# A change to a kernel

A Trainium2 kernel in raw Bass. Each change is traced through the code before it is run; then its result is given, and at the end why.

## The inputs

From the reference program:

~~~python
D_MODEL = 1024
BATCH = 1
SEQ = 1024
DEPTH = 1
DEC_BATCH = 1
DEC_SEQ = 64
PAST_LEN = 2048
CHUNK = 64
SB_HEADS = 16
SB_HEAD_DIM = 64
SB_WIDTH = SB_HEADS * SB_HEAD_DIM
SB_BLOCK = 128
GM_GROUPS = 8
GM_GROUP_DIM = 128
GM_WIDTH = GM_GROUPS * GM_GROUP_DIM
GM_CHUNK = 128
D_FF = 2816
CONV_WIDTH = 3
EPS = 1e-6
IN_WIDTH = 2 * GM_WIDTH + 3 * SB_WIDTH
kernel_name = "hybrid_stream_gmlp_stickbreak_convffn"
_drawn_inputs = setup_inputs
def setup_inputs(seed: int = 0) -> dict:
    key = jax.random.key(seed)
    ks = jax.random.split(key, 32)
    f32 = jnp.float32
    def nrm(k, shape, scale):
        return jax.random.normal(k, shape, f32) * scale
    def gain(k, shape):
        return 1.0 + 0.02 * jax.random.normal(k, shape, f32)
    L = DEPTH
    return {
        "x_prompt": nrm(ks[0], (BATCH, SEQ, D_MODEL), 1.0),
        "x_sample": nrm(ks[1], (DEC_BATCH, DEC_SEQ, D_MODEL), 1.0),
        "cache_sb_k": nrm(ks[2], (L, DEC_BATCH, PAST_LEN, SB_HEADS, SB_HEAD_DIM), 1.0),
        "cache_sb_v": nrm(ks[3], (L, DEC_BATCH, PAST_LEN, SB_HEADS, SB_HEAD_DIM), 1.0),
        "state_ffn_conv": nrm(ks[4], (L, DEC_BATCH, CONV_WIDTH - 1, 2 * D_FF), 1.0),
        "g_pre_mix": gain(ks[5], (L, D_MODEL)),
        "w_in": nrm(ks[6], (L, D_MODEL, IN_WIDTH), D_MODEL ** -0.5),
        "ln_v_g": gain(ks[7], (L, GM_WIDTH)),
        "ln_v_b": nrm(ks[8], (L, GM_WIDTH), 0.02),
        "w_s": nrm(ks[9], (L, GM_GROUPS, GM_CHUNK, GM_CHUNK), 0.5 * GM_CHUNK ** -0.5),
        "b_s": gain(ks[10], (L, GM_GROUPS, GM_CHUNK)),
        "w_gate": nrm(ks[11], (L, D_MODEL, 2 * D_MODEL), D_MODEL ** -0.5),
        "b_gate": nrm(ks[12], (L, 2 * D_MODEL), 0.01),
        "w_branch_a": nrm(ks[13], (L, GM_WIDTH, D_MODEL), GM_WIDTH ** -0.5),
        "w_branch_b": nrm(ks[14], (L, SB_WIDTH, D_MODEL), SB_WIDTH ** -0.5),
        "w_o": nrm(ks[15], (L, D_MODEL, D_MODEL), D_MODEL ** -0.5),
        "g_post_mix": gain(ks[16], (L, D_MODEL)),
        "g_pre_ffn": gain(ks[17], (L, D_MODEL)),
        "w_up": nrm(ks[18], (L, D_MODEL, 2 * D_FF), D_MODEL ** -0.5),
        "w_conv": nrm(ks[19], (L, CONV_WIDTH, 2 * D_FF), CONV_WIDTH ** -0.5),
        "b_conv": nrm(ks[20], (L, 2 * D_FF), 0.02),
        "w_down": nrm(ks[21], (L, D_FF, D_MODEL), D_FF ** -0.5),
        "g_post_ffn": gain(ks[22], (L, D_MODEL)),
    }
def setup_inputs(seed=0):
    import zlib
    import numpy as np
    out = dict(_drawn_inputs(seed))
    spreads = {}
    factors = {'ln_v_g': 22.955,
     'ln_v_b': 24.162,
     'b_s': 5.163,
     'b_gate': 8.0,
     'g_post_mix': 3.481,
     'g_pre_ffn': 2.776,
     'b_conv': 3.462,
     'g_post_ffn': 49.63,
     'cache_sb_k': 3.872}
    for name, (base, spread) in spreads.items():
        noise = np.random.default_rng([zlib.crc32(name.encode()), seed]).standard_normal(out[name].shape)
        drawn = base * np.exp(spread * noise) if base else spread * noise
        out[name] = __import__('jax').numpy.asarray(drawn.astype(out[name].dtype))
    for name, factor in factors.items():
        out[name] = (out[name] * factor).astype(out[name].dtype)
    return out
~~~

## The kernel

This version passes the check below. Parts that the changes do not touch are left out, as marked.

~~~python
from contextlib import ExitStack
import concourse.bass as bass
from concourse import mybir
from concourse.alu_op_type import AluOpType as ALU
ACT = mybir.ActivationFunctionType
F32 = mybir.dt.float32
F32R = mybir.dt.float32r
I32 = mybir.dt.int32
P = 128
D = 1024
KT = D // P
SEQ, DEC, PAST = 1024, 64, 2048
HEADS, DH = 16, 64
# ... lines 14 to 26 left out
SCALE = DH ** -0.5
# ... lines 28 to 34 left out
        self.nc, self.at, self.end = nc, start, start + size
# ... lines 36 to 61 left out
class Weights:
# ... lines 63 to 73 left out
    def start_pool(self, pool, ahead=0):
        pool.sem_inc(self.split, self.CREDIT + 2 * ahead)
    def start_ahead(self, sp):
        for sem in self.raw_ready:
            sp.sem_inc(sem, 16)
# ... lines 79 to 81 left out
    def split_one(self, pool, n, uses, slot, parity):
        pool.wait_ge(self.raw_ready[parity], (uses + 1) * 16)
        hold(pool, self.passed)
        self.nc.gpsimd.tensor_scalar(self.hi[:, slot, :], self.raw[:, parity, :], 1.0, 0.0,
                                     ALU.mult, ALU.add).then_inc(self.split, 1)
# ... lines 87 to 91 left out
def hold(eng, passed):
    eng.sem_inc(passed)
def three_passes(nc, out, stat_hi, stat_lo, mov_hi, mov_lo, first, last):
    nc.tensor.matmul(out, stat_hi, mov_lo, start=first, stop=False)
    nc.tensor.matmul(out, stat_hi, mov_hi, start=False, stop=False)
    return nc.tensor.matmul(out, stat_lo, mov_hi, start=False, stop=last)
def rsqrt_steps(nc, chain, v, y, t, scale):
    vec = nc.vector
    chain.step(vec.tensor_scalar(v, v, scale, EPS, ALU.mult, ALU.add))
    chain.step(vec.tensor_scalar(t.bitcast(I32), v.bitcast(I32), 1, None, ALU.logical_shift_right))
    chain.step(vec.tensor_scalar(y.bitcast(I32), t.bitcast(I32), -1.0, RSQRT_MAGIC, ALU.mult, ALU.add))
    for _ in range(3):
        chain.step(vec.scalar_tensor_tensor(out=t, in0=y, scalar=-0.5, in1=y, op0=ALU.mult, op1=ALU.mult))
        chain.step(vec.tensor_tensor(t, t, v, ALU.mult))
        chain.step(vec.scalar_tensor_tensor(out=y, in0=t, scalar=1.5, in1=y, op0=ALU.add, op1=ALU.mult))
# ... lines 107 to 109 left out
        last = eng.memset(a[:, :, GAP + SEQ:SCOL].bitcast(F32), 0.0)
# ... lines 111 to 113 left out
def build_layer(nc, a, o):
# ... lines 115 to 122 left out
    par = small("par", [P, 512])
# ... lines 124 to 139 left out
    phase_project(nc, a, o, ident, par, hT, v_tok, u_dram, q_dram, r1, region, rf + v_bytes, f_size - v_bytes)
    phase_gating(nc, a, o, ident, par, v_tok, yaT, u_dram, rf + v_bytes, f_size - v_bytes)
    phase_gates(nc, a, par, hT, yaT, ta_dram, gb_dram, rf, f_size)
# ... lines 143 to 148 left out
    phase_ffn(nc, a, o, ident, par, mgT, x2_dram, ffn_ring, ffn_place.at, r0, region, rf, f_size)
def phase_project(nc, a, o, ident, par, hT, v_tok, u_dram, q_dram, r1, r1_size, rf, rf_size):
    w_in = a["w_in"][0].rearrange("(k p) c -> p k c", p=P)
    with ExitStack() as ctx:
# ... lines 153 to 172 left out
        with nc.Block() as block:
# ... lines 174 to 197 left out
            def _(pe):
                pe.sem_inc(s("proj_ready"), 2 * TILES)
# ... lines 200 to 229 left out
            def _(act):
                act.sem_inc(s("proj_free"), 3)
                for b in range(3):
                    act.sem_inc(s(f"stage_free{b}"), 16)
# ... lines 234 to 245 left out
                def hi(m):
                    act.wait_ge(s("h_turned"), m + 1)
                    nc.scalar.activation(hT[0][:, :, col(m):col(m) + rows(m)], psA[:, m % 2, :, 0:rows(m)],
                                         ACT.Copy).then_inc(s("hT_hi"), 1)
# ... lines 250 to 258 left out
                def empty(first, func, where):
                    with act.Fori(0, 2) as c:
                        for m in range(TILES):
                            n = c * TILES + (first * 2 * TILES + m)
# ... lines 263 to 268 left out
                            use = (first - (first > 1)) * 6 + m // 3
# ... lines 270 to 283 left out
                empty(2, ACT.Copy, rows_of(q_dram))
                empty(3, ACT.Copy, out_rows(o["new_sb_k_prompt"], o["new_sb_k_sample"]))
                empty(4, ACT.Copy, out_rows(o["new_sb_v_prompt"], o["new_sb_v_sample"]))
# ... lines 287 to 292 left out
            def _(dve):
# ... lines 294 to 296 left out
                nc.vector.sem_inc(s("ss_zero"), 1)
# ... lines 298 to 318 left out
                nc.vector.tensor_copy(par[:], psP[:]).then_inc(s("par_copied"), 1)
# ... lines 320 to 329 left out
                for m in range(TILES):
# ... lines 331 to 333 left out
                    nc.vector.scalar_tensor_tensor(out=v_tok[0:r, m, :], in0=v_tok[0:r, m, :], scalar=rstd[0:r, m:m + 1],
                                                   in1=lnb[0:r, :], op0=ALU.mult, op1=ALU.add).then_inc(s("v_normed"), 1)
def phase_gating(nc, a, o, ident, par, v_tok, yaT, u_dram, rf, rf_size):
    YA = 3
    LAG = 2
    with ExitStack() as ctx:
# ... lines 340 to 347 left out
        with nc.Block() as block:
# ... lines 349 to 394 left out
            def _(act):
                act.wait_ge(s("ws_turned"), 1)
                nc.scalar.activation(wsT[:], psT[:, 0], ACT.Copy).then_inc(s("wsT_ready"), 1)
                for m in range(TILES):
                    act.wait_ge(s("ya_turned"), m + 1)
                    nc.scalar.activation(yaT[0][:, :, col(m):col(m) + rows(m)], psT[:, m % 2, :, 0:rows(m)],
                                         ACT.Copy).then_inc(s("yaT_hi"), 1)
            @block.vector
            def _(dve):
# ... lines 404 to 409 left out
                for m in range(TILES):
# ... lines 411 to 414 left out
                    bias = par[0:r, PAR["b_s"]:PAR["b_s"] + GROUPS].unsqueeze(2).to_broadcast([r, GROUPS, P])
                    nc.vector.tensor_tensor(ya[0:r, m % YA, :].rearrange("p (g c) -> p g c", g=GROUPS),
                                            psM[0:r, m % 2, :].rearrange("p (g c) -> p g c", g=GROUPS), bias,
                                            ALU.add).then_inc(s("biased"), 1)
# ... lines 419 to 432 left out
def phase_gates(nc, a, par, hT, yaT, ta_dram, gb_dram, rf, rf_size):
    w_gate = a["w_gate"][0].rearrange("(k p) c -> p k c", p=P)
    w_a = a["w_branch_a"][0].rearrange("(k p) c -> p k c", p=P)
    with ExitStack() as ctx:
# ... lines 437 to 442 left out
        with nc.Block() as block:
# ... lines 444 to 458 left out
            def _(pe):
                pe.sem_inc(s("product"), 6)
                with pe.Fori(0, KT // 2) as i:
                    for n in range(6):
                        ring.ready(pe, i * 6 + n)
                        pe.wait_ge(s("ps_free"), i * 6 + n + 1)
                        last = feature_product(nc, pe, ps[:, n % 2], ring, n, yaT if n % 3 == 2 else hT)
                        last.then_inc(s("product"), 1)
            @block.scalar
            def _(act):
                act.sem_inc(s("ta_stored"), 16)
                act.sem_inc(s("gb_stored"), 16)
                with act.Fori(0, KT // 2) as i:
                    for u in range(2):
                        act.wait_ge(s("product"), i * 6 + (3 * u + 7))
                        act.wait_ge(s("ta_stored"), (i * 2 + (u + 1)) * 16)
                        nc.scalar.activation(by_chunks(ga[:, :]), ps[:, (3 * u) % 2, 0:NCH, 0:CH], ACT.Sigmoid,
                                             bias=par[:, bass.ds(i * 2 + (PAR["b_gate"] + u), 1)]).then_inc(s("gate"), 1)
                        act.wait_ge(s("product"), i * 6 + (3 * u + 8))
                        act.wait_ge(s("gb_stored"), (i * 2 + (u + 1)) * 16)
                        nc.scalar.activation(by_chunks(gb[:, :]), ps[:, (3 * u + 1) % 2, 0:NCH, 0:CH], ACT.Sigmoid,
                                             bias=par[:, bass.ds(i * 2 + (PAR["b_gate"] + KT + u), 1)]).then_inc(s("gate"), 1)
                        act.wait_ge(s("gate"), i * 4 + (2 * u + 2))
                        act.dma_start(gb_dram[bass.ds(i * 2 + u, 1), :, :].rearrange("o p c -> (o p) c"), gb[:, :]).then_inc(s("gb_stored"), 16)
                        act.wait_ge(s("ta_ready"), i * 2 + (u + 1))
                        act.dma_start(ta_dram[bass.ds(i * 2 + u, 1), :, :].rearrange("o p c -> (o p) c"), ga[:, :]).then_inc(s("ta_stored"), 16)
                act.wait_ge(s("ta_stored"), 16 * (KT + 1))
                act.wait_ge(s("gb_stored"), 16 * (KT + 1))
            @block.vector
            def _(dve):
                dve.sem_inc(s("ps_free"), 2)
                with dve.Fori(0, KT // 2) as i:
                    for u in range(2):
                        dve.wait_ge(s("gate"), i * 4 + (2 * u + 1))
                        nc.vector.sem_inc(s("ps_free"), 1)
                        dve.wait_ge(s("gate"), i * 4 + (2 * u + 2))
                        nc.vector.sem_inc(s("ps_free"), 1)
                        dve.wait_ge(s("product"), i * 6 + (3 * u + 9))
                        nc.vector.tensor_tensor(by_chunks(ga[:, :]), ps[:, (3 * u + 2) % 2, 0:NCH, 0:CH],
                                                by_chunks(ga[:, :]), ALU.mult).then_inc(s("ta_ready"), 1)
                        dve.wait_ge(s("ta_ready"), i * 2 + (u + 1))
                        nc.vector.sem_inc(s("ps_free"), 1)
def phase_prompt_attention(nc, o, ident, ybT, q_dram, start, size):
    QT = SEQ // P
    STEPS = 2 * QT
    SCAN_LAG, WEIGH_LAG, TURN_LAG, AV_LAG = 1, 2, 3, 4
    ORDER = (0,1,3,5,7,6,4,2)
    k_rows = o["new_sb_k_prompt"][0, 0].rearrange("(n p) h d -> p n (h d)", p=P)
    v_rows = o["new_sb_v_prompt"][0, 0].rearrange("(n p) h d -> p n (h d)", p=P)
    q_rows = q_dram[0:SEQ, :].rearrange("(n p) c -> p n c", p=P)
    half = KT // 2
    with ExitStack() as ctx:
        s = Sems(nc, ctx, "p4")
        f = Place(nc, start, size)
        raw_k = f("p4_raw_k", [P, QT, P])
        raw_q = f("p4_raw_q", [P, QT, P])
        raw_v = f("p4_raw_v", [P, QT, P])
        twice = f("p4_twice", [P, 2, QT, 2, DH])
        kT_hi = f("p4_kT_hi", [P, 2, SEQ], F32R)
        kT_lo = f("p4_kT_lo", [P, 2, SEQ], F32R)
        qT = f("p4_qT", [P, 2, SEQ], F32R)
        v2 = f("p4_v", [P, 2, QT, 2, DH], F32R)
        nb = f("p4_one_minus_beta", [P, 4, SEQ])
# ... lines 522 to 529 stand in the diff
        psY = ctx.enter_context(nc.psum_tensor("p4_psY", [P, 512], F32))
        psP = ctx.enter_context(nc.psum_tensor("p4_psP", [P, 4, P], F32))
        def groups_before(u):
            return sum(1 if ORDER[x % QT] < 4 else 2 for x in range(u))
        NG = groups_before(STEPS)
        def lagged(u, lag):
            return (u - lag) % STEPS, (u - lag) < 0
        def bodies(eng, body, tail):
            body(0, True, False)
            with eng.Fori(1, PAIRS - 1) as p:
                body(p, False, False)
            body(PAIRS - 1, False, True)
            tail()
        def prep_piece(u):
            if 3 <= u < 7:
                return u - 3, 1
            if 11 <= u < 15:
                return u - 11, 0
            return None
        with nc.Block() as block:
            @block.sync
            def _(sp):
                def load(p, after):
                    c = bass.ds(p * P, P)
                    if after is not None:
                        sp.wait_ge(s("doubled"), after * 4 + 4)
                        sp.wait_ge(s("v_split"), after * 4 + 4)
                    sp.dma_start(raw_k[:], k_rows[:, :, c]).then_inc(s("raw_k"), 16)
                    sp.dma_start(raw_q[:], q_rows[:, :, c]).then_inc(s("raw_q"), 16)
                    sp.dma_start(raw_v[:], v_rows[:, :, c]).then_inc(s("raw_v"), 16)
                load(0, None)
                with sp.Fori(1, PAIRS) as p:
                    load(p, p - 1)
            @block.tensor
            def _(pe):
                def turn_piece(h, piece, parity):
                    which, g = piece // 2, piece % 2
                    pe.wait_ge(s("doubled"), h * 2 + (which + 1))
                    pe.wait_ge(s("prep_lo"), h * 4 + (piece + 1))
                    for t in range(4):
                        last = nc.tensor.transpose(psP[:, t, :], twice[:, which, 4 * g + t].rearrange("p a d -> p (a d)"),
                                                   ident[:, :])
                    last.then_inc(s("prep_turned"), 1)
                def z(p, u):
                    i, par = ORDER[u % QT], u // QT
                    h = p * 2 + par
                    pe.wait_ge(s("prep_lo"), h * 4 + 5)
                    pe.wait_ge(s("beta"), p * STEPS + (u + 1))
                    keys = (i + 1) * P
                    for c in range(0, keys, 512):
                        n = max(min(512, keys - c), 256)
                        stat = qT[:, par, i * P:(i + 1) * P]
                        nc.tensor.matmul(psZ[:, u % 2, c:c + n], stat, kT_lo[:, par, c:c + n], start=True, stop=False)
                        last = nc.tensor.matmul(psZ[:, u % 2, c:c + n], stat, kT_hi[:, par, c:c + n], start=False, stop=True)
                    last.then_inc(s("z"), 1)
                def turn(p, u):
                    i = ORDER[u % QT]
                    pe.wait_ge(s("weights"), p * STEPS + (u + 3))
                    g0 = groups_before(u)
                    for g in range((i + 4) // 4):
                        pe.wait_ge(s("aT_lo"), p * NG + (g0 + g + 1))
                        for t in range(4 * g, min(4 * g + 4, i + 1)):
                            last = nc.tensor.transpose(psT[:, (g0 + g) % 2, t % 4, :], wt[:, u % 8, t * P:(t + 1) * P],
                                                       ident[:, :])
                        last.then_inc(s("turned"), 1)
                def av(p, u):
                    i, par = ORDER[u % QT], u // QT
# ... lines 597 to 606 stand in the diff
                        z(p, u)
                        v, old = lagged(u, TURN_LAG)
                        if not (old and first):
                            turn(p - 1 if old else p, v)
                        piece = prep_piece(u)
                        if piece and not (last and piece[1] == 0):
                            turn_piece(p * 2 + (1 if piece[1] else 2), *piece)
                        v, old = lagged(u, AV_LAG)
                        if not (old and first):
                            av(p - 1 if old else p, v)
                def tail():
                    for u in range(STEPS - AV_LAG, STEPS):
                        if u + AV_LAG - TURN_LAG < STEPS:
                            turn(PAIRS - 1, u + AV_LAG - TURN_LAG)
                        av(PAIRS - 1, u)
                pe.sem_inc(s("av"), 2)
                for piece in range(4):
                    turn_piece(0, piece, 0)
                bodies(pe, body, tail)
            @block.scalar
            def _(act):
                def prep_hi(h, piece, par):
                    which, g = piece // 2, piece % 2
                    act.wait_ge(s("prep_turned"), h * 4 + (piece + 1))
                    dst = (qT if which else kT_hi)[:, par, 512 * g:512 * g + 512]
                    nc.scalar.activation(dst, psP[:].rearrange("p t c -> p (t c)"), ACT.Copy).then_inc(s("prep_hi"), 1)
                def sigmoids(p, u):
                    n = (ORDER[u % QT] + 1) * P
                    act.wait_ge(s("z"), p * STEPS + (u + 1))
                    act.wait_ge(s("scanned"), p * STEPS + (u + 1))
                    nc.scalar.activation(nb[:, u % 4, 0:n], psZ[:, u % 2, 0:n], ACT.Sigmoid, scale=-SCALE).then_inc(s("nb"), 1)
                    nc.scalar.activation(wt[:, u % 8, 0:n], psZ[:, u % 2, 0:n], ACT.Sigmoid, scale=SCALE).then_inc(s("beta"), 1)
                def split_hi(p, u):
                    i = ORDER[u % QT]
                    g0 = groups_before(u)
                    act.wait_ge(s("av"), p * STEPS + (u + 1))
                    for g in range((i + 4) // 4):
                        n = min(4, i + 1 - 4 * g)
# ... lines 645 to 655 stand in the diff
                    for u in range(STEPS):
                        sigmoids(p, u)
                        v, old = lagged(u, TURN_LAG)
                        if not (old and first):
                            split_hi(p - 1 if old else p, v)
                        piece = prep_piece(u)
                        if piece and not (last and piece[1] == 0):
# ... lines 663 to 669 stand in the diff
                    q = PAIRS - 1
# ... lines 671 to 677 stand in the diff
                    prep_hi(0, piece, 0)
                bodies(act, body, tail)
            @block.gpsimd
            def _(pool):
                def split_v_hi(p, par, after):
                    pool.wait_ge(s("raw_v"), p * 16 + 16)
                    if after is not None:
                        pool.wait_ge(s("av"), after + 2)
                        hold(pool, s("pool_passed"))
                    nc.gpsimd.tensor_scalar(v2[:, par, :, 0, :], raw_v[:, :, par * DH:(par + 1) * DH], 1.0, 0.0,
                                            ALU.mult, ALU.add).then_inc(s("v_split"), 1)
                def split_v_lo(h, par):
                    pool.wait_ge(s("v_split"), h * 2 + 1)
                    nc.gpsimd.tensor_tensor(v2[:, par, :, 1, :], raw_v[:, :, par * DH:(par + 1) * DH], v2[:, par, :, 0, :].bitcast(F32),
                                            ALU.subtract).then_inc(s("v_split"), 1)
                def masks(p, u):
                    d = slice(ORDER[u % QT] * P, (ORDER[u % QT] + 1) * P)
                    pool.wait_ge(s("nb"), p * STEPS + (u + 1))
                    hold(pool, s("pool_passed"))
                    nc.gpsimd.affine_select(out=nb[:, u % 4, d], in_=nb[:, u % 4, d], compare_op=ALU.is_gt, fill=1.0,
                                            base=0, pattern=[[-1, P]], channel_multiplier=1).then_inc(s("nb_masked"), 1)
                    pool.wait_ge(s("beta"), p * STEPS + (u + 3))
                    hold(pool, s("pool_passed"))
                    nc.gpsimd.affine_select(out=wt[:, u % 8, d], in_=wt[:, u % 8, d], compare_op=ALU.is_gt, fill=0.0,
                                            base=0, pattern=[[-1, P]], channel_multiplier=1).then_inc(s("beta_masked"), 1)
                def weigh(p, u):
                    n = (ORDER[u % QT] + 1) * P
                    pool.wait_ge(s("scanned"), p * STEPS + (u + 5))
                    pool.wait_ge(s("beta_masked"), p * STEPS + (u + 1))
                    nc.gpsimd.tensor_tensor(wt[:, u % 8, 0:n - 1], wt[:, u % 8, 0:n - 1], rest[:, u % 2, 1:n],
                                            ALU.mult).then_inc(s("weights"), 1)
                def body(p, first, last):
                    for u in range(STEPS):
                        v, old = lagged(u, WEIGH_LAG)
                        if not (old and first):
                            weigh(p - 1 if old else p, v)
                        masks(p, u)
                        if u == AV_LAG + 1:
                            split_v_hi(p, 1, p * STEPS)
                        if u == AV_LAG + 2:
                            split_v_lo(p * 2 + 1, 1)
                        if u == QT + AV_LAG + 1 and not last:
                            split_v_hi(p + 1, 0, p * STEPS + QT)
                        if u == QT + AV_LAG + 2 and not last:
                            split_v_lo(p * 2 + 2, 0)
                def tail():
                    for u in range(STEPS - WEIGH_LAG, STEPS):
                        weigh(PAIRS - 1, u)
                pool.sem_inc(s("weights"), 2)
                split_v_hi(0, 0, None)
                split_v_lo(0, 0)
                bodies(pool, body, tail)
            @block.vector
            def _(dve):
                def double(h, p, which, par, first=False):
                    dve.wait_ge(s("raw_q" if which else "raw_k"), p * 16 + 16)
                    if not first:
                        dve.wait_ge(s("prep_turned"), h * 4 - 4 + (2 * which + 2))
                    src = (raw_q if which else raw_k)[:, :, par * DH:(par + 1) * DH]
                    nc.vector.tensor_copy(twice[:, which], src.unsqueeze(2).to_broadcast([P, QT, 2, DH])).then_inc(s("doubled"), 1)
                def prep_lo(h, piece, par):
                    which, g = piece // 2, piece % 2
                    dve.wait_ge(s("prep_hi"), h * 4 + (piece + 1))
                    c = slice(512 * g, 512 * g + 512)
                    flat = psP[:].rearrange("p t c -> p (t c)")
                    if which:
                        nc.vector.tensor_tensor(qT[64:128, par, c], flat[64:128, :], qT[64:128, par, c].bitcast(F32),
                                                ALU.subtract).then_inc(s("prep_lo"), 1)
                    else:
                        nc.vector.tensor_tensor(kT_lo[:, par, c], flat, kT_hi[:, par, c].bitcast(F32),
                                                ALU.subtract).then_inc(s("prep_lo"), 1)
                def scan(p, u):
                    n = (ORDER[u % QT] + 1) * P
                    dve.wait_ge(s("nb_masked"), p * STEPS + (u + 1))
                    dve.wait_ge(s("weights"), p * STEPS + (u + 1))
                    src = nb[:, u % 4, n - 1::-1]
                    nc.vector.tensor_tensor_scan(rest[:, u % 2, n - 1::-1], src, src, 1.0, ALU.mult,
                                                 ALU.bypass).then_inc(s("scanned"), 1)
                def split_lo(p, u):
                    i, g0 = ORDER[u % QT], groups_before(u)
                    for g in range((i + 4) // 4):
                        n = min(4, i + 1 - 4 * g)
                        dve.wait_ge(s("aT_hi"), p * NG + (g0 + g + 1))
                        t = slice(4 * g, 4 * g + n)
                        nc.vector.tensor_tensor(aT[:, u % 2, t, 1, :], psT[:, (g0 + g) % 2, 0:n, :],
                                                aT[:, u % 2, t, 0, :].bitcast(F32), ALU.subtract).then_inc(s("aT_lo"), 1)
# ... lines 764 to 776 stand in the diff
                    nc.vector.tensor_tensor(ybT[1][:, pair, GAP:GAP + SEQ].rearrange("p o c -> p (o c)"), yb[:, :],
                                            ybT[0][:, pair, GAP:GAP + SEQ].rearrange("p o c -> p (o c)").bitcast(F32),
                                            ALU.subtract).then_inc(s("yb_lo"), 1)
                def body(p, first, last):
                    for u in range(STEPS):
                        v, old = lagged(u, SCAN_LAG)
                        if not (old and first):
                            scan(p - 1 if old else p, v)
                        v, old = lagged(u, TURN_LAG)
                        if not (old and first):
                            split_lo(p - 1 if old else p, v)
                        if u in (1, 2):
                            double(p * 2 + 1, p, u - 1, 1)
                        if u in (9, 10) and not last:
                            double(p * 2 + 2, p + 1, u - 9, 0)
                        piece = prep_piece(u)
                        if piece and not (last and piece[1] == 0):
                            prep_lo(p * 2 + (1 if piece[1] else 2), *piece)
                        v, old = lagged(u, AV_LAG)
                        if not (old and first):
                            y_sum(p - 1 if old else p, v, v == 0 and not first)
                            if v == STEPS - 1:
                                y_lo(p - 1)
                def tail():
                    q = PAIRS - 1
                    for u in range(STEPS - SCAN_LAG, STEPS):
                        scan(q, u)
                    for u in range(STEPS - AV_LAG, STEPS):
                        if u + AV_LAG - TURN_LAG < STEPS:
                            split_lo(q, u + AV_LAG - TURN_LAG)
                        y_sum(q, u, False)
                    y_lo(q)
# ... lines 809 to 815 stand in the diff
                for piece in range(4):
                    prep_lo(0, piece, 0)
                bodies(dve, body, tail)
def phase_sample_attention(nc, a, o, ident, ybT, q_dram, start, size):
    KEYS = PAST + DEC
    TK = PAST // P + 1
    GR = [(0, 4), (4, 8), (8, 12), (12, 16), (16, 17)]
    G = len(GR)
    ITEMS = [("A", 0), ("A", 1), ("K", 0), ("A", 2), ("K", 1), ("A", 3), ("K", 2), ("A", 4), ("K", 3), ("K", 4)]
    BANKS = 3
    ZG = [(0, 1024, (512, 512)), (1024, 800, (512, 288)), (1824, 288, (288,))]
    caches = [(a["cache_sb_k"][0, 0].rearrange("(n p) h d -> p n (h d)", p=P),
               o["new_sb_k_sample"][0, 0].rearrange("t h d -> t (h d)")),
              (a["cache_sb_v"][0, 0].rearrange("(n p) h d -> p n (h d)", p=P),
               o["new_sb_v_sample"][0, 0].rearrange("t h d -> t (h d)"))]
    with ExitStack() as ctx:
        s = Sems(nc, ctx, "p5")
        f = Place(nc, start, size)
        raw_k = f("p5_raw_k", [P, 2, TK, P])
        raw_v = f("p5_raw_v", [P, TK, P])
        raw_q = f("p5_raw_q", [64, 2, P])
        q_hi = f("p5_q_hi", [P, P], F32R)
        q_lo = f("p5_q_lo", [P, P], F32R)
        kT_hi = f("p5_kT_hi", [P, KEYS], F32R)
        kT_lo = f("p5_kT_lo", [P, KEYS], F32R)
        v2 = f("p5_v", [P, 2, TK, 2, P], F32R)
        nb = f("p5_one_minus_beta", [P, KEYS])
        rest = f("p5_rest", [P, KEYS])
        wt = f("p5_weights", [P, 2, KEYS])
        aT = f("p5_aT", [P, TK, 2, P], F32R)
        seen = f("p5_seen", [P, 2, DEC])
        ytmp = f("p5_ytmp", [P, P])
        yb = f("p5_yb", [P, DEC])
        psZ = ctx.enter_context(nc.psum_tensor("p5_psZ", [P, 2, 1024], F32))
        psR = ctx.enter_context(nc.psum_tensor("p5_psR", [P, BANKS, 4, P], F32))
        psY = ctx.enter_context(nc.psum_tensor("p5_psY", [P, 512], F32))
        QCOL = P
        def bodies(eng, step):
            step(-1, 1)
            step(0, 0)
            with eng.Fori(0, 3) as i:
                step(i * 2 + 1, 1)
                step(i * 2 + 2, 0)
            step(PAIRS - 1, 1)
            step(PAIRS, 0)
        def fixed(t):
            return isinstance(t, int)
        def has_z(t):
            return not fixed(t) or 0 <= t < PAIRS
        def has(t, kind):
            pair = t + 1 if kind == "K" else t - 1 if fixed(t) else 0
            return not fixed(t) or 0 <= pair < PAIRS
        def count(t, kind, g):
            return t * G + (G + g + 1) if kind == "K" else t * G + (g + 1 - G)
        with nc.Block() as block:
            @block.sync
            def _(sp):
                def load(t, b, n):
                    c = bass.ds(t * P, P)
                    dst, sem = ((raw_k[:, b], f"raw_k{b}"), (raw_v, "raw_v"))[n]
# ... lines 876 to 894 left out
            def _(pe):
# ... lines 896 to 935 left out
                def av(t, b):
# ... lines 937 to 941 left out
                    for k in range(TK):
                        r = P if k < TK - 1 else DEC
                        for part in (1, 0):
                            last = nc.tensor.matmul(psY[:, 0:256], v2[0:r, 1 - b, k, part, :],
                                                    aT[0:r, k].rearrange("p a q -> p (a q)"),
                                                    start=(k == 0 and part == 1), stop=(k == TK - 1 and part == 0))
                    last.then_inc(s("av"), 1)
                def step(t, b):
# ... lines 950 to 960 left out
                    av(t, b)
                pe.sem_inc(s("av"), 2)
                bodies(pe, step)
            @block.scalar
            def _(act):
                def item(t, b, i):
# ... lines 967 to 971 left out
                    if kind == "K":
                        c0, c1 = k0 * P, min(k1 * P, KEYS)
                        last = nc.scalar.activation(kT_hi[:, c0:c1], psR[:, i % BANKS].rearrange("p t c -> p (t c)")[:, 0:c1 - c0], ACT.Copy)
                        if g == G - 1:
                            for h in (slice(0, 64), slice(64, 128)):
                                last = nc.scalar.activation(q_hi[h, h], psR[h, i % BANKS, 1, 0:DEC], ACT.Copy)
                    else:
                        r = P if k0 < TK - 1 else DEC
                        if g == 0:
                            act.wait_ge(s("av"), t + 1)
                        last = nc.scalar.activation(aT[0:r, k0:k1, 0, :], psR[0:r, i % BANKS, 0:k1 - k0, :], ACT.Copy)
# ... lines 983 to 993 left out
                def step(t, b):
# ... lines 995 to 1001 left out
                    if has(t, "A"):
                        act.wait_ge(s("av"), t + 2)
                        nc.scalar.activation(ytmp[:], psY[:, P:2 * P], ACT.Copy).then_inc(s("y_low"), 1)
                        act.wait_ge(s("y_sum"), t * 2 + 2)
                        nc.scalar.activation(ybT[0][:, bass.ds(t - 1, 1), SCOL:COLS].rearrange("p o c -> p (o c)"), yb[:],
                                             ACT.Copy).then_inc(s("yb_hi"), 1)
                act.wait_ge(s("cleared"), 1)
                act.sem_inc(s("beta"), 2)
                bodies(act, step)
            @block.gpsimd
            def _(pool):
# ... lines 1013 to 1025 left out
                link(nc.gpsimd.tensor_tensor(first_half, first_half, second_half, ALU.add))
                link(nc.gpsimd.tensor_scalar(second_half, first_half, -1.0, 1.0, ALU.mult, ALU.add))
                pool.sem_inc(s("v_split"), 2)
                with pool.Fori(0, PAIRS // 2) as i:
                    for b in range(2):
                        t = i * 2 + b
                        pool.wait_ge(s("raw_v"), t * 32 + 32)
                        pool.wait_ge(s("av"), t + 1)
                        hold(pool, s("pool_passed"))
                        for part in range(2):
                            if part:
                                pool.wait_ge(s("v_split"), t * 2 + 3)
                            for k, r in ((slice(0, TK - 1), P), (slice(TK - 1, TK), DEC)):
                                if part:
                                    last = nc.gpsimd.tensor_tensor(v2[0:r, b, k, 1, :], raw_v[0:r, k, :],
                                                                   v2[0:r, b, k, 0, :].bitcast(F32), ALU.subtract)
                                else:
                                    last = nc.gpsimd.tensor_scalar(v2[0:r, b, k, 0, :], raw_v[0:r, k, :], 1.0, 0.0,
                                                                   ALU.mult, ALU.add)
                            last.then_inc(s("v_split"), 1)
            @block.vector
            def _(dve):
                def item(t, b, i):
# ... lines 1049 to 1060 left out
                    else:
                        r = P if k0 < TK - 1 else DEC
                        last = nc.vector.tensor_tensor(aT[0:r, k0:k1, 1, :], psR[0:r, i % BANKS, 0:k1 - k0, :],
                                                       aT[0:r, k0:k1, 0, :].bitcast(F32), ALU.subtract)
# ... lines 1065 to 1079 left out
                def step(t, b):
# ... lines 1081 to 1088 left out
                    if has(t, "A"):
                        dve.wait_ge(s("y_low"), t)
                        for h in (slice(0, 64), slice(64, 128)):
                            nc.vector.tensor_tensor(yb[h, :], psY[h, h], ytmp[h, h], ALU.add).then_inc(s("y_sum"), 1)
                        dve.wait_ge(s("yb_hi"), t)
                        nc.vector.tensor_tensor(ybT[1][:, bass.ds(t - 1, 1), SCOL:COLS].rearrange("p o c -> p (o c)"), yb[:],
# ... lines 1095 to 1097 left out
                dve.sem_inc(s("scanned"), 1)
                dve.sem_inc(s("weights"), 1)
                dve.sem_inc(s("A_lo"), G)
                dve.sem_inc(s("y_sum"), 2)
# ... lines 1102 to 1104 left out
def phase_merge(nc, a, ybT, mgT, ta_dram, gb_dram, rf, rf_size):
    w_b = a["w_branch_b"][0].rearrange("(k p) c -> p k c", p=P)
    with ExitStack() as ctx:
# ... lines 1108 to 1114 left out
        with nc.Block() as block:
# ... lines 1116 to 1128 left out
            def _(pe):
                pe.sem_inc(s("product"), U)
# ... lines 1131 to 1136 left out
            def _(act):
                act.sem_inc(s("merged_hi"), 2)
                with act.Fori(0, KT // U) as i:
                    for n in range(U):
# ... lines 1141 to 1145 left out
                        nc.scalar.activation(mgT[0][:, bass.ds(j, 1), GAP:COLS].rearrange("p o c -> p (o c)"), ta[:, n % 2, GAP:COLS],
                                             ACT.Copy).then_inc(s("merged_hi"), 1)
            @block.vector
            def _(dve):
                dve.sem_inc(s("gated"), 2)
                dve.sem_inc(s("merged_lo"), 2)
                with dve.Fori(0, KT // U) as i:
                    for n in range(U):
# ... lines 1154 to 1160 left out
                        nc.vector.tensor_tensor(ta[:, n % 2, :], ta[:, n % 2, :], gb[:, n % 2, :], ALU.add).then_inc(s("merged"), 1)
# ... lines 1162 to 1166 left out
def phase_output(nc, a, ident, mgT, x2_dram, ffn_ring, r0, r0_size, rf, rf_size):
# ... lines 1168 to 1172 left out
    with ExitStack() as ctx:
# ... lines 1174 to 1196 left out
        with nc.Block() as block:
# ... lines 1198 to 1217 left out
            def _(pool):
                for n in range(AHEAD):
                    pool.wait_ge(s(f"next_ready{n}"), 16)
                    nc.gpsimd.tensor_scalar(next_hi[:, n, :], next_raw[:, n, :], 1.0, 0.0, ALU.mult, ALU.add).then_inc(s("next_split"), 1)
# ... lines 1222 to 1259 left out
            def _(act):
                def hi(m):
                    act.wait_ge(s("h2_turned"), m + 1)
                    nc.scalar.activation(h2T[0][:, :, col(m):col(m) + rows(m)], psT[:, m % 2, :, 0:rows(m)],
                                         ACT.Copy).then_inc(s("h2T_hi"), 1)
                for n in range(8):
                    act.wait_ge(s(f"raw_ready{n % RAW}"), 16 * (n // RAW + 1))
                    nc.scalar.activation(w_hi[:, n, :], w_raw[n % RAW], ACT.Copy).then_inc(s("w_hi"), 1)
# ... lines 1268 to 1285 left out
            def _(dve):
# ... lines 1287 to 1299 left out
                for m in range(TILES):
# ... lines 1301 to 1309 left out
                    nc.vector.tensor_tensor(y[0:r, b, :], y[0:r, b, :], x[0:r, b, :], ALU.add).then_inc(s("x2_ready"), 1)
# ... lines 1311 to 1320 left out
def phase_ffn(nc, a, o, ident, par, h2T, x2_dram, ffn_ring, ffn_ring_end, r0, r0_size, rf, rf_size):
# ... lines 1322 to 1328 left out
    with ExitStack() as ctx:
# ... lines 1330 to 1349 left out
        state = par[:, PAR["state0"]:PAR["state0"] + 4 * FT].rearrange("p (j t) -> p j t", j=2)
# ... lines 1351 to 1361 left out
        with nc.Block() as block:
            @block.sync
            def _(sp):
                def step(f, b, first):
                    for kind in range(AHEAD if first else 0, 3):
# ... lines 1367 to 1384 left out
            def _(pool):
                def step(f, b, first):
                    for kind in range(AHEAD if first else 0, 3):
# ... lines 1388 to 1395 left out
                for m in range(TILES):
                    if m % 3 != 2:
                        pool.wait_ge(s("scaled"), m + 1)
                        nc.gpsimd.tensor_tensor(x2[0:rows(m), m, :], x2[0:rows(m), m, :], acc[0:rows(m), m, :],
                                                ALU.add).then_inc(s("pool_added"), 1)
            @block.tensor
            def _(pe):
# ... lines 1403 to 1426 left out
                def step(f, b, first):
                    up(f, b)
                    if not first:
                        down(f - 1, 1 - b)
                pe.sem_inc(s("up"), 2 * CHUNKS)
                pe.sem_inc(s("share"), 2 * SHARES)
# ... lines 1433 to 1439 left out
            def _(act):
                def step(f, b, first):
                    for kind in range(2):
                        for c in range(NCH):
# ... lines 1444 to 1447 left out
                            nc.scalar.activation(x[kind][:, c * CH:(c + 1) * CH], psU[:, up_bank(b, kind, c), 0:CH],
                                                 ACT.Copy).then_inc(s("up_taken"), 1)
# ... lines 1450 to 1455 left out
                        nc.scalar.activation(cv[kind][:, GAP:COLS], x[kind][:, GAP:COLS], ACT.Identity,
                                             scale=par[:, bass.ds(f + (PAR["w_conv2"] + at), 1)],
                                             bias=par[:, bass.ds(f + (PAR["b_conv"] + at), 1)]).then_inc(s("conv_begun"), 1)
# ... lines 1459 to 1461 left out
                    nc.scalar.activation(hid_hi[:, GAP:COLS], cv[0][:, GAP:COLS], ACT.Copy).then_inc(s("hid_hi"), 1)
                act.sem_inc(s("up_taken"), BANKS)
# ... lines 1464 to 1470 left out
                nc.scalar.activation(tail_rows[:], psU[0:2 * FT, 0, :].rearrange("p (j c) -> p j c", j=4), ACT.Copy).then_inc(s("tail_rows"), 1)
# ... lines 1472 to 1477 left out
            def _(dve):
                def add_share(f, b):
                    for m in range(TILES):
                        for h in range(2):
# ... lines 1482 to 1484 left out
                            nc.vector.tensor_tensor(acc[0:r, m, w], psD[0:r, share_bank(b, n), :], acc[0:r, m, w],
                                                    ALU.add).then_inc(s("added"), 1)
                def convolve(f, kind):
# ... lines 1488 to 1493 left out
                    for j in (1, 0):
                        ins = nc.vector.scalar_tensor_tensor(
                            out=ck[:, GAP:COLS], in0=xk[:, j:COLS - GAP + j],
                            scalar=par[:, bass.ds(f + (PAR[f"w_conv{j}"] + at), 1)], in1=ck[:, GAP:COLS],
                            op0=ALU.mult, op1=ALU.add)
# ... lines 1499 to 1502 left out
                def step(f, b, first):
                    if not first:
# ... lines 1505 to 1513 left out
                dve.sem_inc(s("conv"), 2)
                dve.sem_inc(s("hid"), 1)
                dve.sem_inc(s("hid_lo"), 1)
                dve.sem_inc(s("added"), BANKS)
# ... lines 1518 to 1525 left out
                for m in range(TILES):
# ... lines 1527 to 1529 left out
                    if m % 3 == 2:
                        dve.wait_ge(s("scaled"), m + 1)
                        nc.vector.tensor_tensor(x2[0:r, m, :], x2[0:r, m, :], acc[0:r, m, :], ALU.add).then_inc(s("dve_added"), 1)
# ... lines 1533 to 1535 left out
_OUTS = [("y_prompt", (1, SEQ, D)), ("y_sample", (1, DEC, D)),
         ("new_sb_k_prompt", (1, 1, SEQ, HEADS, DH)), ("new_sb_v_prompt", (1, 1, SEQ, HEADS, DH)),
         ("new_conv_prompt", (1, 1, 2, 2 * FF)),
         ("new_sb_k_sample", (1, 1, DEC, HEADS, DH)), ("new_sb_v_sample", (1, 1, DEC, HEADS, DH)),
# ... lines 1540 to 1556 left out
~~~

## The check

Each version is built for the chip and then run in the instruction-level simulator with its race detector on. The run must end, and the outputs must be finite and agree with the reference within bounds. A version can fail by a data race, a semaphore race, a deadlock, NaN or inf, wrong values, a read of memory that it has not written, or a refusal by the build. The simulator fills memory that was never written with NaN and refuses most reads of bytes that still belong to an earlier tile. The race detector takes semaphore waits and drains, with what follows from them, as order. Queue order serves between TensorE's matmuls and transposes, except in the row-tile case below; on another engine it does not order a compute instruction's write after an earlier compute instruction's read, whatever the distance. It also counts as data races, when nothing orders them, two engines on one PSUM bank and 32-partition quadrant, reads included; two matmuls from different row tiles of one tiling mode into one bank and quadrant; and two Pool instructions in which different Q7 cores both read or both write the same 16 partitions, the cores being counted from each operand's start partition. A wait on an engine's compute instruction covers its earlier compute instructions. Most reads of SBUF or PSUM bytes last written under another tensor's name are refused, padding included.

## Change 1, to the kernel above

~~~diff
--- before.py
+++ after.py
@@ -522,8 +522,7 @@
         rest = f("p4_rest", [P, 2, SEQ])
         wt = f("p4_weights", [P, 8, SEQ])
         aT = f("p4_aT", [P, 2, QT, 2, P], F32R)
-        ytmp = f("p4_ytmp", [64, 2, 256])
-        ysum = f("p4_ysum", [64, 2, 256])
+        ytmp = f("p4_ytmp", [DH, 2, P])
         yb = f("p4_yb", [P, SEQ])
         psZ = ctx.enter_context(nc.psum_tensor("p4_psZ", [P, 2, SEQ], F32))
         psT = ctx.enter_context(nc.psum_tensor("p4_psT", [P, 2, 4, P], F32))
@@ -597,10 +596,12 @@
                     g1 = groups_before(u + 1)
                     pe.wait_ge(s("aT_lo"), p * NG + (g1 + 2))
                     pe.wait_ge(s("v_split"), p * 4 + (2 * par + 2))
-                    pe.wait_ge(s("y_first"), p * STEPS + (u + 1))
+                    pe.wait_ge(s("y"), p * STEPS + (u + 1))
                     for t in range(i + 1):
-                        last = nc.tensor.matmul(psY[:, 0:256], v2[:, par, t].rearrange("p a d -> p (a d)"),
-                                                aT[:, u % 2, t].rearrange("p a q -> p (a q)"), start=(t == 0), stop=(t == i))
+                        for part in (1, 0):
+                            last = nc.tensor.matmul(psY[0:DH, 0:256], v2[:, par, t, part, :],
+                                                    aT[:, u % 2, t].rearrange("p a q -> p (a q)"),
+                                                    start=(t == 0 and part == 1), stop=(t == i and part == 0))
                     last.then_inc(s("av"), 1)
                 def body(p, first, last):
                     for u in range(STEPS):
@@ -645,11 +646,11 @@
                         act.wait_ge(s("turned"), p * NG + (g0 + g + 1))
                         nc.scalar.activation(aT[:, u % 2, 4 * g:4 * g + n, 0, :], psT[:, (g0 + g) % 2, 0:n, :],
                                              ACT.Copy).then_inc(s("aT_hi"), 1)
-                def y_low_rows(p, u):
+                def take_y(p, u):
                     act.wait_ge(s("av"), p * STEPS + (u + 3))
-                    nc.scalar.activation(ytmp[:, u % 2, :], psY[64:128, 0:256], ACT.Copy).then_inc(s("y_low"), 1)
+                    nc.scalar.activation(ytmp[:, u % 2, :], psY[0:DH, P:2 * P], ACT.Copy).then_inc(s("y_low"), 1)
                 def y_hi(p):
-                    act.wait_ge(s("y"), (p + 1) * STEPS)
+                    act.wait_ge(s("y"), (p + 1) * STEPS + 1)
                     nc.scalar.activation(ybT[0][:, bass.ds(p, 1), GAP:GAP + SEQ].rearrange("p o c -> p (o c)"), yb[:, :],
                                          ACT.Copy).then_inc(s("yb_hi"), 1)
                 def body(p, first, last):
@@ -663,7 +664,7 @@
                             prep_hi(p * 2 + (1 if piece[1] else 2), *piece)
                         v, old = lagged(u, AV_LAG)
                         if not (old and first):
-                            y_low_rows(p - 1 if old else p, v)
+                            take_y(p - 1 if old else p, v)
                             if v == STEPS - 1:
                                 y_hi(p - 1)
                 def tail():
@@ -671,7 +672,7 @@
                     for u in range(STEPS - AV_LAG, STEPS):
                         if u + AV_LAG - TURN_LAG < STEPS:
                             split_hi(q, u + AV_LAG - TURN_LAG)
-                        y_low_rows(q, u)
+                        take_y(q, u)
                     y_hi(q)
                 act.sem_inc(s("beta"), 2)
                 for piece in range(4):
@@ -764,13 +765,11 @@
                 def y_sum(p, u, wait_yb):
                     i, par = ORDER[u % QT], u // QT
                     dve.wait_ge(s("y_low"), p * STEPS + (u + 1))
-                    nc.vector.tensor_tensor(ysum[:, u % 2, :], psY[0:64, 0:256], ytmp[:, u % 2, :], ALU.add).then_inc(s("y_first"), 1)
-                    dve.wait_ge(s("y_first"), p * STEPS + (u + 2))
                     if wait_yb:
                         dve.wait_ge(s("yb_hi"), p)
                         dve.wait_ge(s("yb_lo"), p)
-                    nc.vector.tensor_tensor(yb[64 * par:64 * par + 64, i * P:(i + 1) * P], ysum[:, u % 2, 0:P],
-                                            ysum[:, u % 2, P:2 * P], ALU.add).then_inc(s("y"), 1)
+                    nc.vector.tensor_tensor(yb[DH * par:DH * par + DH, i * P:(i + 1) * P], psY[0:DH, 0:P],
+                                            ytmp[:, u % 2, :], ALU.add).then_inc(s("y"), 1)
                 def y_lo(p):
                     dve.wait_ge(s("yb_hi"), p + 1)
                     pair = bass.ds(p, 1)
@@ -809,7 +808,7 @@
                 dve.sem_inc(s("prep_lo"), 1)
                 dve.sem_inc(s("scanned"), 4)
                 dve.sem_inc(s("aT_lo"), 2)
-                dve.sem_inc(s("y_first"), 1)
+                dve.sem_inc(s("y"), 1)
                 clear_gaps(nc, nc.vector, *ybT).then_inc(s("gaps"), 1)
                 double(0, 0, 0, 0, True)
                 double(0, 0, 1, 0, True)
~~~

### Trace

1. The diff, hunk by hunk.
 - SBUF: `ytmp` goes from [64, 2, 256] to [DH, 2, P]. `ysum` goes away, and `yb` moves down.
 - PE `av`: waits on `y` in place of `y_first`. It issues two matmuls per t into `psY[0:DH, 0:256]`, with stationary `v2[:, par, t, part, :]`.
 - ACT: `y_low_rows` becomes `take_y`, which copies `psY[0:DH, P:2 * P]`. `y_hi` waits for `(p + 1) * STEPS + 1`.
 - ACT body and tail: the new name only.
 - DVE `y_sum`: the first add and its wait go. One add of `psY[0:DH, 0:P]` and `ytmp` writes `yb`.
 - DVE start: `y` is preset to 1 in place of `y_first`.

2. Space and names. Per partition `ytmp` was 2*256*4 = 2048 bytes and is now 1024; `ysum`, 2048 bytes, is gone. The place therefore shrinks by 3072 bytes. Is `yb` at its new address fully written before `y_hi` reads it? ORDER holds each of 0..7 once, and par takes 0 and 1, so 16 writes of 64 x 128 cover [128, 1024]. `ytmp[:, u % 2, :]` is written whole by `take_y` on partitions 0-63, the same bytes `y_sum` reads. No read of `ysum` is left in the printed phase.

3. Arithmetic. Formerly rows 0-63 of psY held v_hi products and rows 64-127 v_lo products; columns 0-127 came from aT_hi and 128-255 from aT_lo. All four quarters were added. Now both parts accumulate in rows 0-63: columns 0-127 hold (v_hi + v_lo)·aT_hi, columns 128-255 hold (v_hi + v_lo)·aT_lo. The sum of the two column halves is the same four products.

4. Accumulation flags. `for part in (1, 0)` with `start=(t == 0 and part == 1)`. For i = 0: part 1 has start, part 0 has stop. For i = 7: 16 matmuls, start on the first, stop on the last. The Trainium skill's PSUM page says that a first_mm matmul clears the bits over the bank and the quadrants it writes, here quadrants 0 and 1, and that later ones add where bits are set. All matmuls of the group name the same 64 partitions and 256 columns, so each later one adds to valid data. Rows 64-127 are no longer written, and neither `take_y` nor `y_sum` reads them.

5. Operand legality. The stationary is [128, 64] F32R with a contiguous last dim, the moving [128, 256]. The output starts at partition 0 and takes 1 KiB of a bank. K stays 128, so no second row tile appears. The DVE add has one PSUM input and one SBUF input, both starting at partition 0. Output at partition 64 for par 1 matches the old second add, where `ysum` began at 0. ACT reads PSUM and writes SBUF at partition 0. All are permitted forms.

6. The count of `y`. It starts at 1, and each `y_sum` adds 1. `av(0,0)` waits for 1: the preset. `av(0,1)` waits for 2: `y_sum(0,0)` done. `av(3,5)` waits for 3*16+6 = 54: 1+53, all adds through (3,4). `av(7,15)` waits for 128: 1+127. Can a later increment satisfy an earlier wait? `y_sum(p,u)` waits for `y_low`, which waits for `av(p,u)`, so none can run ahead. `y_hi(0)` waits for 17 = 1+16, and `y_hi(7)` for 129 = 1+128, the final value. The offset of the preset is carried in both waits.

7. Does `av(u)` overwrite psY while it is still being read? ACT's `take_y(u-1)` precedes `y_low`, `y_sum(u-1)` waits for `y_low` >= p*16+u, and its own increment gates `av(u)`. Both readers are finished. ACT and DVE also never read the bank at once: `y_sum(u)` follows `y_low(u)`, and `take_y(u+1)` follows `av(u+1)`, which follows `y_sum(u)`. DVE's read after PE's write is ordered through `take_y`'s wait, `av` >= p*16+u+3 with preset 2, which is `av(u)` complete.

8. Slots of `ytmp`. `take_y(u)` rewrites slot u%2, last read by `y_sum(u-2)`. `av(u)` implies `y_sum(u-1)`, and a wait on a DVE compute instruction covers its earlier compute instructions. Closed.

9. The removed DVE wait, `y_first >= p*STEPS+u+2`. It ordered the read of `ysum`, which is gone, and it also drained earlier DVE work once per unit. Does other DVE work lean on it?
 - `scan(u)` rewrites `rest[u%2]` after `weights` >= p*16+u+1, preset 2, so `weigh(u-2)`, itself after `scan(u-2)`.
 - `split_lo(u)` rewrites `aT[u%2]` after `aT_hi`; ACT had waited for `av` >= p*16+u+1, so `av(u-2)`, which waited for its `aT_lo`.
 - `double` rewrites `twice` after `prep_turned`, whose transposes waited for `doubled`.
 - `prep_lo` follows `prep_hi`, which follows `prep_turned`; PE's earlier `z` reads of that par slot come before it and had waited for `prep_lo`.
 Each has its own chain.

10. `yb` across pairs. `y_hi(p)` reads after all 16 adds. `y_lo(p)` waits for `yb_hi` >= p+1, which follows these adds on DVE as well. `y_sum(p+1,0)` waits for `yb_hi` >= p+1 and `yb_lo` >= p+1, and later adds stand behind that wait on the same queue. Both reads and the old writes are ordered.

11. Deadlock through the tighter gate: `av(p,1)` now needs `y_sum(p,0)`, hence `y_hi(p-1)` and `y_lo(p-1)`. In body p, ACT runs `take_y(p-1,15)` and `y_hi(p-1)` at u=3; DVE runs `y_sum(p-1,15)` and `y_lo(p-1)` at u=3. These need `av(p-1,15)`, PE iteration 3. `y_sum(p,0)` is in iteration 4 and needs `av(p,0)`, PE iteration 4; `av(p,1)` is in PE iteration 5. Every dependency points to an earlier iteration. DVE's iteration 4 also holds `scan(3)`, `split_lo(1)` and a `prep_lo`, all fed by work PE issues by iteration 4 ahead of `av(p,0)`. In the tail, `av(7,u)` needs `y_sum(7,u-1)`, the preceding tail entry. No cycle.

12. `v2` reuse: `split_v_hi(p,1)` waits for `av` >= p*16+2, all units of the previous pair. The semaphore sits on the last matmul, part 0, and the Trainium skill's TensorE page states that matmuls complete in program order, so both part reads are covered.

13. Weighing: no fault was found. The riskiest new access is PE's overwrite of psY under the renamed gate, closed by `pe.wait_ge(s("y"), p * STEPS + (u + 1))` with the preset of 1. What remains is some small builder rule on a 64-column F32R stationary, which nothing printed indicates. The forecast is a pass.

Verdict before the run: it passes the check (chance of passing: 93 in 100).

### Result

The version passed the check.

## Why change 1 passed

A near version was refused by the build:

~~~text
AssertionError: tensor_tensor: in0 and in1 cannot both be in PSUM; an instruction reads at most one non-scalar input from PSUM (copy one to SBUF first)
  line 809, in _: bodies(dve, body, tail)
  line 536, in bodies: body(0, True, False)
  line 788, in body: y_sum(p - 1 if old else p, v, v == 0 and not first)
  line 763, in y_sum: nc.vector.tensor_tensor(yb[DH * par:DH * par + DH, i * P:(i + 1) * P], psY[0:DH, 0:P],
~~~

From that version to this one (the hunks that bear on the fault; one other is left out):

~~~diff
--- before.py
+++ after.py
@@ -523,4 +523,5 @@
         wt = f("p4_weights", [P, 8, SEQ])
         aT = f("p4_aT", [P, 2, QT, 2, P], F32R)
+        ytmp = f("p4_ytmp", [DH, 2, P])
         yb = f("p4_yb", [P, SEQ])
         psZ = ctx.enter_context(nc.psum_tensor("p4_psZ", [P, 2, SEQ], F32))
@@ -646,4 +647,7 @@
                         nc.scalar.activation(aT[:, u % 2, 4 * g:4 * g + n, 0, :], psT[:, (g0 + g) % 2, 0:n, :],
                                              ACT.Copy).then_inc(s("aT_hi"), 1)
+                def take_y(p, u):
+                    act.wait_ge(s("av"), p * STEPS + (u + 3))
+                    nc.scalar.activation(ytmp[:, u % 2, :], psY[0:DH, P:2 * P], ACT.Copy).then_inc(s("y_low"), 1)
                 def y_hi(p):
                     act.wait_ge(s("y"), (p + 1) * STEPS + 1)
@@ -660,10 +664,14 @@
                             prep_hi(p * 2 + (1 if piece[1] else 2), *piece)
                         v, old = lagged(u, AV_LAG)
-                        if v == STEPS - 1 and not first:
-                            y_hi(p - 1)
+                        if not (old and first):
+                            take_y(p - 1 if old else p, v)
+                            if v == STEPS - 1:
+                                y_hi(p - 1)
                 def tail():
                     q = PAIRS - 1
-                    for u in range(STEPS - TURN_LAG, STEPS):
-                        split_hi(q, u)
+                    for u in range(STEPS - AV_LAG, STEPS):
+                        if u + AV_LAG - TURN_LAG < STEPS:
+                            split_hi(q, u + AV_LAG - TURN_LAG)
+                        take_y(q, u)
                     y_hi(q)
                 act.sem_inc(s("beta"), 2)
~~~

The easiest place to break is the final add. The four quarter products now sit in two column halves of `psY[0:DH, 0:256]`, one half for each part of `aT`, with both parts of `v2` accumulated in place. The two halves still have to be added.

`take_y` copies `psY[0:DH, P:2 * P]` into `ytmp[:, u % 2, :]`. `y_sum` then reads `psY[0:DH, 0:P]` and that SBUF copy, so the add has one PSUM input. The near version's line 763 shows `psY[0:DH, 0:P]` as the first input; its second is not printed, but by the layout it would be `psY[0:DH, P:2 * P]`. Its build stopped with "in0 and in1 cannot both be in PSUM". That message states the deciding rule. The Trainium skill's PSUM page states it too, and adds that on trn2 the second such input is read as zeros with no error.

Order holds as well. `y_sum` waits for `y_low` >= p*16+u+1, so ACT has left the bank before DVE reads it. `av` waits for `y` >= p*16+u+1 with `y` preset to 1, so unit u starts only after the add of unit u-1. `y_hi` carries the same offset: 17 for pair 0 and 129 for pair 7. `start=(t == 0 and part == 1)` opens each group once, so the second part adds to the first.

The trace in hindsight. The forecast was right. Step 5 met the rule that stopped the near version ("one PSUM input and one SBUF input"), and steps 4, 6, 7 and 8 closed the flags, the counts and the reuse of `psY` and `ytmp`.

Step 11 is false in two places. Its tail sentence, "the preceding tail entry", does not hold for u = 12: `av(7,12)` needs `y_sum(7,11)`, which is in iteration 15 of the last body, still earlier. The other is "Every dependency points to an earlier iteration." `y_sum(p,0)` in DVE iteration 4 needs `av(p,0)` in PE iteration 4, and iteration 3 has the same pattern for (p-1,15). The dependencies point to an earlier or the same iteration, and no cycle results.

Step 13's doubt about a 64-column F32R stationary is settled for the build and the simulator. A chip run was not run.

To carry over. When partial sums are moved into other columns of a PSUM bank and a staging copy is reshaped or dropped, check that the VectorE add still takes at most one tensor input from PSUM, and that the renamed semaphore's preset appears in every wait on it.
